# A change to a kernel

A Trainium2 kernel in raw Bass. Each change is traced through the code before it is run; then its result is given, and at the end why.

## The inputs

From the reference program:

~~~python
D_MODEL = 2048
BATCH = 1
SEQ = 512
DEPTH = 1
MLA_V_DIM = 128
MLA_HEADS = (D_MODEL // 2) // MLA_V_DIM
MLA_NOPE_DIM = 128
MLA_ROPE_DIM = 64
MLA_QK_DIM = MLA_NOPE_DIM + MLA_ROPE_DIM
Q_LORA_RANK = 512
KV_LORA_RANK = 512
ROPE_THETA = 10000.0
SWA_HEAD_DIM = 64
SWA_HEADS = (D_MODEL // 2) // SWA_HEAD_DIM
SWA_KV_HEADS = 2
SWA_GROUP = SWA_HEADS // SWA_KV_HEADS
WINDOW = 128
NUM_BUCKETS = 32
MAX_DISTANCE = 128
Q_BLOCK = 128
MIX_WIDTH = MLA_HEADS * MLA_V_DIM + SWA_HEADS * SWA_HEAD_DIM
D_FF = ((-(-8 * D_MODEL // 3)) + 255) // 256 * 256
IN_SIZES = (Q_LORA_RANK, KV_LORA_RANK, MLA_ROPE_DIM,
            SWA_HEADS * SWA_HEAD_DIM, SWA_KV_HEADS * SWA_HEAD_DIM, SWA_KV_HEADS * SWA_HEAD_DIM)
IN_WIDTH = sum(IN_SIZES)
RMS_EPS = 1e-6
NEG_INF = -1e30
kernel_name = "hymba_mla_swa_sink_t5_sandwich"
_drawn_inputs = setup_inputs
def setup_inputs(seed: int = 0) -> dict:
    key = jax.random.key(seed)
    ks = jax.random.split(key, 20)
    f32 = jnp.float32
    def w(k, shape, fan_in):
        return jax.random.normal(k, shape, f32) * fan_in ** -0.5
    def gain(k, shape):
        return 1.0 + 0.05 * jax.random.normal(k, shape, f32)
    x = jax.random.normal(ks[0], (BATCH, SEQ, D_MODEL), f32)
    positions = jnp.broadcast_to(jnp.arange(SEQ, dtype=jnp.int32)[None, :], (BATCH, SEQ))
    return {
        "x": x,
        "positions": positions,
        "g_mix_pre": gain(ks[1], (DEPTH, D_MODEL)),
        "w_in": w(ks[2], (DEPTH, D_MODEL, IN_WIDTH), D_MODEL),
        "g_cq": gain(ks[3], (DEPTH, Q_LORA_RANK)),
        "g_ckv": gain(ks[4], (DEPTH, KV_LORA_RANK)),
        "w_uq": w(ks[5], (DEPTH, Q_LORA_RANK, MLA_HEADS * MLA_QK_DIM), Q_LORA_RANK),
        "w_ukv": w(ks[6], (DEPTH, KV_LORA_RANK, MLA_HEADS * (MLA_NOPE_DIM + MLA_V_DIM)), KV_LORA_RANK),
        "sinks": 0.5 * jax.random.normal(ks[7], (DEPTH, SWA_HEADS), f32),
        "rel_bias": 0.5 * jax.random.normal(ks[8], (NUM_BUCKETS, SWA_HEADS), f32),
        "w_o": w(ks[9], (DEPTH, MIX_WIDTH, D_MODEL), MIX_WIDTH),
        "g_mix_post": gain(ks[10], (DEPTH, D_MODEL)),
        "g_ffn_pre": gain(ks[11], (DEPTH, D_MODEL)),
        "w_gate": w(ks[12], (DEPTH, D_MODEL, D_FF), D_MODEL),
        "w_up": w(ks[13], (DEPTH, D_MODEL, D_FF), D_MODEL),
        "w_down": w(ks[14], (DEPTH, D_FF, D_MODEL), D_FF),
        "g_ffn_post": gain(ks[15], (DEPTH, D_MODEL)),
    }
def setup_inputs(seed=0):
    import zlib
    import numpy as np
    out = dict(_drawn_inputs(seed))
    spreads = {}
    factors = {'sinks': 8.0}
    for name, (base, spread) in spreads.items():
        noise = np.random.default_rng([zlib.crc32(name.encode()), seed]).standard_normal(out[name].shape)
        drawn = base * np.exp(spread * noise) if base else spread * noise
        out[name] = __import__('jax').numpy.asarray(drawn.astype(out[name].dtype))
    for name, factor in factors.items():
        out[name] = (out[name] * factor).astype(out[name].dtype)
    return out
~~~

## The kernel

This version passes the check below. Parts that the changes do not touch are left out, as marked.

~~~python
import math
from contextlib import ExitStack
import numpy as np
import concourse.bass as bass
from concourse import mybir
F32 = mybir.dt.float32
F32R = mybir.dt.float32r
I32 = mybir.dt.int32
ALU = mybir.AluOpType
ACT = mybir.ActivationFunctionType
AX = mybir.AxisListType
P = 128
D = 2048
S = 512
DFF = 5632
TB = S // P
KD = D // P
LORA = 512
KL = LORA // P
# ... lines 20 to 28 left out
EPS = 1e-6
NEG = -1e30
MLA_SCALE = 1.0 / math.sqrt(NOPE + ROPE)
SWA_SCALE = 1.0 / math.sqrt(SWA_DIM)
# ... lines 33 to 45 stand in the diff
Q_OUT = Q_MLA + 2 * PAIRS
# ... lines 47 to 54 left out
PT_W = 512 + 384 + 512
# ... lines 56 to 61 left out
    for _ in range(4):
# ... lines 63 to 69 left out
    half = NUM_BUCKETS // 2
# ... lines 71 to 79 left out
    half = ROPE // 2
    f = np.float32(ROPE_THETA) ** (-np.arange(half, dtype=np.float32) / np.float32(half))
    return np.tile(f.astype(np.float32), P // half)[:, None]
def build(nc, x, positions, g_mix_pre, w_in, g_cq, g_ckv, w_uq, w_ukv, sinks, rel_bias, w_o,
          g_mix_post, g_ffn_pre, w_gate, w_up, w_down, g_ffn_post, buckets, inv_freq, out):
    ctx = ExitStack()
    with ctx:
        base = nc.sbuf_base + 31 & ~31
        def sb(name, kb, shape, dt=F32):
            return nc.alloc_sbuf_tensor_at(name, shape, dt, offset=base + int(kb * 1024))
        def sem(name):
            return ctx.enter_context(nc.semaphore(name))
        assert nc.sbuf_top - base >= int(222.5 * 1024)
# ... lines 93 to 98 stand in the diff
        small = sb("small", 221.5, [P, 112])
        cos_t = sb("cos_t", 50, [P, S])
# ... lines 101 to 109 left out
        gckv, gcq = gains[:, 2 * KD:2 * KD + KL], gains[:, 2 * KD + KL:]
# ... lines 111 to 127 left out
        w_ms, w_y, w_a = (sb(n, 170 + 2 * i, [P, S]) for i, n in enumerate(("w_ms", "w_y", "w_a")))
        rcol0 = sb("rcol0", 176, [P, TB, P])
# ... lines 130 to 147 stand in the diff
        bias_t = [sb(f"bias{b}", kb, [P, 4, 256]) for b, kb in enumerate((206, 154))]
        sp = [sb(f"sp{b}", kb, [P, 4, 256]) for b, kb in enumerate((210, 214, 186, 190))]
        qn = [sb("qn_hi", 70, [P, 2, S], F32R), sb("qn_lo", 74, [P, 2, S], F32R)]
# ... lines 151 to 155 left out
        t_sb = sb("t_sb", 206, [P, S])
        t_a = sb("t_a", 208, [P, S])
# ... lines 158 to 164 stand in the diff
        mixt = [sb(f"mixt{kg}", kb, [P, 2, 2, 4, 256], F32R) for kg, kb in enumerate((150, 166, 134, 118))]
# ... lines 166 to 206 left out
        bank = [pair_[i // 2][:, i % 2, :] for i in range(8)]
# ... lines 208 to 213 left out
        raw_in = [sem(f"raw_in{i}") for i in range(2)]
# ... lines 215 to 232 left out
        sq_added = sem("sq_added")
        s_norm = sem("s_norm")
        hi_ready = sem("hi_ready")
        sumsq_x = sem("sumsq_x")
        root_done = sem("root_done")
        squares = sem("squares")
# ... lines 239 to 243 left out
        s_out = sem("s_out")
        s_low = sem("s_low")
# ... lines 246 to 262 left out
        ukv_hi = sem("ukv_hi")
# ... lines 264 to 286 left out
        lo_ready = sem("lo_ready")
        link_s = sem("link_s")
        brow_ready = sem("brow_ready")
        gain_cols = sem("gain_cols")
        mean_done = sem("mean_done")
        rcol_ready = sem("rcol_ready")
        rrow_ready = sem("rrow_ready")
        act_l = sem("act_l")
        angle_done = sem("angle_done")
        taken = sem("taken")
        normed = sem("normed")
        q_lo = sem("q_lo")
        s_max = sem("s_max")
# ... lines 300 to 302 left out
        r_in = sem("r_in")
        r_done = sem("r_done")
# ... lines 305 to 319 left out
        used = sem("used")
        sumsq_c = sem("sumsq_c")
# ... lines 322 to 324 left out
        s_pv = sem("s_pv")
        m_proj = sem("m_proj")
        r_swap = sem("r_swap")
# ... lines 328 to 342 left out
            return t[:, :].rearrange("p (k n) -> p k n", k=KD)
# ... lines 344 to 351 stand in the diff
                return [(whi[slot][:, :], o_raw[(q - Q_OUT) % 3][:, :], wlo[slot][:, :])]
            if q == Q_KR:
# ... lines 354 to 360 left out
            for c0, w, a in ((0, NOPE, 0), (NOPE, ROPE, 2 * NOPE)):
                hi, lo = (k4(t, 384)[:, :, a:a + 2 * w].rearrange("p k (h n) -> p k h n", h=2)
                          for t in (whi[slot], low_part(q)))
                out_.append((hi, src[:, :, :, c0:c0 + w], lo))
            return out_
# ... lines 366 to 376 stand in the diff
        N_PAIRS = N_KR + PER_PAIR * PAIRS
        N_MIX = N_PAIRS + KD
        N_KG2 = N_PAIRS - 1 + 4
        N_ROTATED = N_KR + PER_PAIR * (PAIRS - 1) + 7
        UNITS = 16
        HALF_PANELS = {2: (0, 0), 4: (1, 0), 8: (0, 1), 12: (1, 1)}
        def split_hi(q, slot):
            if q >= Q_OUT:
                nc.scalar.wait_ge(o_in[(q - Q_OUT) % 3], 16 * ((q - Q_OUT) // 3 + 1))
            else:
                nc.scalar.wait_ge(raw_in[slot], q * 8 if slot == 0 else (q - 1) * 8 + 16)
# ... lines 388 to 394 left out
        def split_lo(q, slot):
            nc.vector.wait_ge(hi_ready, q + 1)
            for hi, src, dst in split_parts(q, slot):
                last = nc.vector.tensor_tensor(dst, src, f(hi), ALU.subtract)
            last.then_inc(lo_ready, 1)
# ... lines 400 to 411 left out
            return bank[3 if h % 2 and h < MLA_HEADS - 1 else 7]
# ... lines 413 to 424 stand in the diff
            half, g, j = i // 16, i // 8 % 2, i % 8
# ... lines 426 to 448 left out
        PLAIN = 7 * (ITERS - 1)
        FORMS = PLAIN + 4
        PLAIN_BLOCKS = ((0, 0, 0), (1, 0, 1), (2, 1, 0), (3, 1, 1))
# ... lines 452 to 520 left out
        LOADS = {}
# ... lines 522 to 747 left out
        def _(pool):
# ... lines 749 to 760 left out
            for b in range(2):
# ... lines 762 to 791 stand in the diff
                                    base=0, pattern=[[-1, P]], channel_multiplier=1).then_inc(made_m, 1)
            for t in mp:
                nc.gpsimd.memset(t[:, 2, 384:512], 0.0).then_inc(made_m, 1)
            for p in range(1, PAIRS):
                pool.wait_ge(r_in, p + 1)
                swap_halves(t_b, t_sb)
            def add_t2_to_b11(half):
                s1, s2, _ = slots(0)
                pool.wait_ge(u_lo, unit_no(0, 0, 2 * half + 1) + 1)
                pool.wait_ge(g_sum, half + 3)
                nc.gpsimd.dma_start(w_slot[s1][half][:, :, :], w_slot[s2][half][:, :, :],
                                    accum_op=ALU.add).then_inc(t3_in[half], 16)
# ... lines 804 to 806 left out
        def _(act):
            def copy_hi(dst, src, scale=None):
                if scale is None:
                    nc.scalar.activation(dst, src, ACT.Copy).then_inc(act_h, 1)
                else:
                    nc.scalar.activation(dst, src, ACT.Copy, scale=scale).then_inc(act_h, 1)
# ... lines 813 to 872 left out
            def transposed_out(u):
                if u >= 2:
                    act.wait_ge(s_pv, u - 1)
                for kb, h in halves(u):
# ... lines 877 to 896 stand in the diff
                    for hd in range(4):
# ... lines 898 to 912 stand in the diff
                    load_band(0)
                if q == Q_SQ + 1:
                    load_band(1)
                for s in panel_windows(q):
# ... lines 917 to 960 stand in the diff
            def exponentials(h):
# ... lines 962 to 967 left out
            def transposed_hi(h):
                if h >= 2:
                    act.wait_ge(m_pv, h - 1)
                for i, (o, w) in enumerate(PT_PARTS):
                    act.wait_ge(m_t, 3 * h + i + 1)
                    nc.scalar.activation(mpt[h % 2][0][:, o:o + w], bank[4 + i][:, 0:w],
                                         ACT.Copy).then_inc(m_hi, 1)
            def head_out(h):
                act.wait_ge(m_pv, h + 1)
                nc.scalar.activation(mix_m[:, h, :], value_bank(h), ACT.Copy).then_inc(m_out, 1)
# ... lines 978 to 989 left out
# ... lines 990 to 995 stand in the diff
                    act.wait_ge(m_pv, 2 * p)
                copy_from(m_proj, proj + 5, vn[0][:, 0:2, :], bank[2].rearrange("p (t n) -> p t n", t=2))
                for hh in range(2):
                    copy_from(r_done, p + 2, qr[hh][64 * hh:64 * hh + 64, :], t_a[64 * hh:64 * hh + 64, :])
                if p == PAIRS - 1:
                    act.wait_ge(s_out, UNITS)
# ... lines 1002 to 1011 left out
                else:
# ... lines 1013 to 1018 stand in the diff
# ... lines 1019 to 1293 left out
        def _(dve):
# ... lines 1295 to 1299 left out
            def sub_lo(dst, src, hi):
                lows[0] += 1
                dve.wait_ge(act_h, lows[0])
                nc.vector.tensor_tensor(dst, src, f(hi), ALU.subtract).then_inc(act_l, 1)
# ... lines 1304 to 1357 left out
            def angles():
                for c in two_pi_pieces():
                    link(nc.vector.scalar_tensor_tensor(out=ang[:, :], in0=kh[:, :], scalar=-2048.0 * c,
                                                        in1=ang[:, :], op0=ALU.mult, op1=ALU.add))
                    link(nc.vector.scalar_tensor_tensor(out=ang[:, :], in0=kk[:, :], scalar=-c, in1=ang[:, :],
# ... lines 1363 to 1380 stand in the diff
                    rows, other = slice(64 * e, 64 * e + 64), slice(64 - 64 * e, 128 - 64 * e)
# ... lines 1382 to 1385 left out
            def value_add(u):
                gh, _, n, _ = unit(u)
                dve.wait_ge(s_low, u + 1)
                for e in range(2):
                    high, low = (t[0:64, 256 * e:256 * e + 256].rearrange("p (c n) -> p c n", c=2)
                                 for t in (bank[7], pv_low))
                    c0 = 2 * (gh % 2)
                    last = nc.vector.tensor_tensor(mix_s[gh // 2][64 * e:64 * e + 64, c0:c0 + 2, P * n:P * n + P],
                                                   high, low, ALU.add)
                last.then_inc(s_out, 1)
            def reciprocal_of(u):
                dve.wait_ge(s_exp, u + 1)
# ... lines 1398 to 1405 stand in the diff
                    if n == 0:
                        dve.wait_ge(band_in[gh % 2], 16 * (gh // 2 + 1))
# ... lines 1408 to 1414 stand in the diff
                    link(last)
                    heads = slice(4 * gh, 4 * gh + 4)
                    nc.vector.scalar_tensor_tensor(out=stat(s, NEGM), in0=stat(s, MAXI), scalar=-SWA_SCALE,
                                                   in1=sink_neg[:, heads], op0=ALU.mult,
                                                   op1=ALU.min).then_inc(s_max, 1)
                    dve.wait_ge(s_max, s + 1)
                    nc.vector.tensor_tensor(stat(s, SINKN), stat(s, NEGM), sink[:, heads],
                                            ALU.add).then_inc(s_sink, 1)
                if 1 <= s < UNITS + 1:
                    reciprocal_of(s - 1)
                if 3 <= s < UNITS + 3:
                    u = s - 3
                    for kb, h in halves(u):
# ... lines 1428 to 1448 stand in the diff
                    nc.vector.tensor_tensor(kraw[64:128, :], kraw[0:64, :], kr_low[0:64, :], ALU.add)
                    nc.vector.tensor_tensor(kraw[0:64, :], kraw[0:64, :], kr_low[0:64, :],
                                            ALU.add).then_inc(taken, 1)
                elif what == "sk":
                    for i in range(4):
                        g, e = i // 2, i % 2
                        last = take(skd[64 * e:64 * e + 64, g, :], slice(64 * g, 64 * g + 64))
                    last.then_inc(taken, 1)
# ... lines 1457 to 1465 stand in the diff
                if q == 2:
                    angles()
                if q == 3:
# ... lines 1469 to 1497 stand in the diff
                if h >= 2:
                    dve.wait_ge(m_t, 3 * (h - 1))
                for i in range(TB):
                    w = P * (i + 1)
                    dve.wait_ge(m_qk, 4 * h + i + 1)
                    nc.vector.tensor_tensor_reduce(
                        mp[h % 2][:, i, 0:w], bank[i][:, 0:w], tri[:, 384 - P * i:512], 1.0, -3e38,
                        ALU.add, ALU.max, stat(h, MAXI)[:, i:i + 1]).then_inc(m_max, 1)
                dve.wait_ge(m_max, 4 * h + 4)
                nc.vector.tensor_scalar(stat(h, NEGM), stat(h, MAXI), -MLA_SCALE, None,
                                        ALU.mult).then_inc(m_neg, 1)
            def probabilities(h):
                dve.wait_ge(m_exp, 4 * h + 4)
                link(nc.vector.reciprocal(stat(h, RECI), stat(h, TOTAL)))
                for i in range(TB):
                    blk = mp[h % 2][:, i, 0:P * (i + 1)]
                    nc.vector.tensor_scalar(blk, blk, stat(h, RECI)[:, i:i + 1], None,
                                            ALU.mult).then_inc(m_norm, 1)
            def transposed_lo(h):
                for i, (o, w) in enumerate(PT_PARTS):
# ... lines 1518 to 1538 stand in the diff
                sub_lo(kn[1][:, 1, :], bank[1], kn[0][:, 1, :])
                sub_lo(vn[1][:, 0:2, :], bank[2].rearrange("p (t n) -> p t n", t=2), vn[0][:, 0:2, :])
# ... lines 1541 to 1967 left out
        def _(pe):
# ... lines 1969 to 1987 left out
            def first_panels(q, k):
                hi, lo = k16(whi[q]), k16(wlo[q])
# ... lines 1990 to 2027 left out
            for k in range(8, KD):
# ... lines 2029 to 2050 stand in the diff
                    last.then_inc(s_qk, 1)
                if 3 <= s < UNITS + 3:
                    u = s - 3
                    if u == 0:
                        pe.wait_ge(taken, Q_SQ + 1)
                    pe.wait_ge(s_norm, u + 1)
                    for kb, h in halves(u):
                        if h >= 3:
                            pe.wait_ge(s_lo, h - 2)
                        for cc in range(2):
                            for e in range(2):
                                o = P * (2 * e + cc)
                                last = nc.tensor.transpose(half_bank(h)[:, o:o + P],
                                                           sp[u % 4][:, 2 * cc + e, P * kb:P * kb + P], ident[:, :])
                        last.then_inc(s_t, 1)
                if s >= 4:
                    u = s - 4
                    gh, g, n, lo = unit(u)
                    if u >= 1:
                        pe.wait_ge(s_out, u)
                    parts = [(kb, h, i) for kb, h in halves(u) for i in range(2)]
                    for m, (kb, h, i) in enumerate(parts):
                        pe.wait_ge(s_lo, h + 1)
                        last = nc.tensor.matmul(bank[7], sv_parts[:, n - 1 + kb, g, :], spt[u % 2][i][:, kb, :],
                                                start=m == 0, stop=m == len(parts) - 1)
                    last.then_inc(s_pv, 1)
            pe.wait_ge(gain_cols, 2)
            for q in range(2, N_IN):
# ... lines 2079 to 2084 stand in the diff
                        nc.tensor.matmul(in_bank(q), hi[:, k, :], act_hi0[:, k, :], start=k == 0, stop=False)
                        last = nc.tensor.matmul(in_bank(q), hi[:, k, :], act_lo0[:, k, :], start=False,
                                                stop=k == KD - 1)
# ... lines 2088 to 2102 stand in the diff
            def rotary_queries(p):
                q = Q_MLA + 2 * p
                pe.wait_ge(lo_ready, q + 1)
                if p:
                    pe.wait_ge(m_max, 4 * (2 * p - 1) + 1)
                hi, lo = k4(whi[q % 2], 384), k4(low_part(q), 384)
                for k in range(KL):
                    r = [w[:, k, 2 * NOPE:384] for w in (hi, lo)]
                    last = three(bank[0], r, (cq[0][:, k, :], cq[1][:, k, :]), k == 0, k == KL - 1)
                last.then_inc(m_proj, 1)
            def queries(p, hh):
# ... lines 2114 to 2119 stand in the diff
                    last = three(bank[1 + hh], (hi[:, k, c0:c0 + P], lo[:, k, c0:c0 + P]),
                                 (cq[0][:, k, :], cq[1][:, k, :]), k == 0, k == KL - 1)
                last.then_inc((m_proj, used)[hh], 1)
            def keys_of(p, hh):
                hi, lo = k4(whi[Q_UKV % 2]), k4(low_part(Q_UKV + 2 * p))
# ... lines 2125 to 2128 left out
                last.then_inc(m_proj, 1)
            def values_of(p, t, b):
                hi, lo = k4(whi[Q_UKV % 2]), k4(low_part(Q_UKV + 2 * p))
# ... lines 2132 to 2135 left out
                if t % 2:
                    last.then_inc((m_proj, used)[t // 2], 1)
            def scores(h):
                p, hh = h // 2, h % 2
                done = N_KR + PER_PAIR * p
                for i in (range(TB) if hh else (0, 1, 3, 2)):
                    if hh:
                        pe.wait_ge(m_max, 4 * (h - 1) + i + 1)
                    elif i < 3:
# ... lines 2145 to 2150 stand in the diff
                pe.wait_ge(act_l, done + 7)
# ... lines 2152 to 2170 left out
            def values(h):
                p, hh = h // 2, h % 2
# ... lines 2173 to 2182 left out
            def out_product(i, k, t):
                half, g, j, cb, kg = o_panel(i)
                q = Q_OUT + i
                hi, lo = k4(whi[q % 2]), k4(wlo[q % 2])
                if i < 8 and j % 2 == 0 and t == 0:
                    pe.wait_ge(act_l, N_KG2 - 3 + k if i == 0 else N_PAIRS + 2 * j + k + 1)
# ... lines 2189 to 2195 left out
            def out_products(i):
                for n, t in ([(k, t) for k in range(4) for t in range(2)] if i % 8 < 6
                             else [(k, t) for t in range(2) for k in range(4)]):
                    last = out_product(i, n, t)
# ... lines 2200 to 2221 stand in the diff
                    pe.wait_ge(m_out, 2 * p - 1)
                else:
                    pe.wait_ge(s_out, UNITS)
# ... lines 2225 to 2231 left out
                else:
                    pe.wait_ge(lo_ready, Q_OUT + 1)
# ... lines 2234 to 2390 left out
~~~

## The check

Each version is built for the chip and then run in the instruction-level simulator with its race detector on. The run must end, and the outputs must be finite and agree with the reference within bounds. A version can fail by a data race, a semaphore race, a deadlock, NaN or inf, wrong values, a read of memory that it has not written, or a refusal by the build. The simulator fills memory that was never written with NaN and refuses most reads of bytes that still belong to an earlier tile. The race detector takes semaphore waits and drains, with what follows from them, as order. Queue order serves between TensorE's matmuls and transposes, except in the row-tile case below; on another engine it does not order a compute instruction's write after an earlier compute instruction's read, whatever the distance. It also counts as data races, when nothing orders them, two engines on one PSUM bank and 32-partition quadrant, reads included; two matmuls from different row tiles of one tiling mode into one bank and quadrant; and two Pool instructions in which different Q7 cores both read or both write the same 16 partitions, the cores being counted from each operand's start partition. A wait on an engine's compute instruction covers its earlier compute instructions. Most reads of SBUF or PSUM bytes last written under another tensor's name are refused, padding included.

## Change 1, to the kernel above

~~~diff
--- before.py
+++ after.py
@@ -33,13 +33,15 @@
 C_Q, C_KV, C_KR, C_SQ = 0, 512, 1024, 1088
 C_SK = C_SQ + SWA_HEADS * SWA_DIM
 C_SV = C_SK + 128
-IN_PANELS = ([("ckv", j, C_KV + P * j) for j in range(KL)] + [("cq", j, C_Q + P * j) for j in range(KL)]
-             + [("kr", 0, C_KR), ("sk", 0, C_SK), ("sv", 0, C_SV)]
-             + [("sq", j, C_SQ + P * j) for j in range(8)])
+IN_PANELS = ([("cq", j, C_Q + P * j) for j in range(KL)] + [("sk", 0, C_SK), ("sv", 0, C_SV)]
+             + [("sq", j, C_SQ + P * j) for j in range(8)]
+             + [("ckv", j, C_KV + P * j) for j in range(KL)] + [("kr", 0, C_KR)])
 N_IN = len(IN_PANELS)
 Q_KR = [what for what, _, _ in IN_PANELS].index("kr")
 Q_SQ = [what for what, _, _ in IN_PANELS].index("sq")
 Q_UNITS = Q_SQ + 2
+Q_CKV = [what for what, _, _ in IN_PANELS].index("ckv")
+LATENT_AT = (KL, Q_KR)
 PAIRS = MLA_HEADS // 2
 Q_MLA = N_IN
 Q_UKV = Q_MLA + 1
@@ -93,6 +95,7 @@
         raw = [sb(f"raw{i}", 8 * i, [P, 2048]) for i in range(2)]
         whi = [sb(f"whi{i}", 16 + 8 * i, [P, 2048], F32R) for i in range(2)]
         wlo = [sb(f"wlo{i}", 32 + 8 * i, [P, 2048], F32R) for i in range(2)]
+        wlo_ckv = sb("wlo_ckv", 178, [P, 2048], F32R)
         wlo_raw = [sb(f"wlo_raw{i}", 8 * i, [P, 2048], F32R) for i in range(2)]
         ident = sb("ident", 220, [P, P])
         ones = sb("ones", 221, [P, P])
@@ -130,18 +133,19 @@
         rrow0 = sb("rrow0", 160, [P, S])
         ckv = [sb("ckv_hi", 118, [P, KL, S], F32R), sb("ckv_lo", 126, [P, KL, S], F32R)]
         cq = [sb("cq_hi", 134, [P, KL, S], F32R), sb("cq_lo", 142, [P, KL, S], F32R)]
-        craw = [sb("craw_kv", 150, [P, KL, S]), sb("craw_q", 162, [P, KL, S])]
+        craw = [sb("craw_q", 142, [P, KL, S]), sb("craw_kv", 126, [P, KL, S])]
+        latent = (cq, ckv)
         skd = sb("skd", 150, [P, 2, S])
         svt = sb("svt", 154, [P, S])
         kraw = sb("kraw", 158, [P, S])
         kr_low = sb("kr_low", 156, [P, S])
         sqt = sb("sqt", 176, [P, S])
-        sq_sum = sb("sq_sum", 204, [P, S])
+        sq_sum = [sb("sq_sum_q", 204, [P, S]), sb("sq_sum_kv", 150, [P, S])]
         sq = [sb(f"sq{i}", 150 + 2 * i, [P, S]) for i in range(2)]
         sq_parts = [sb(f"sq_parts{i}", 162 + 8 * i, [P, 4, S], F32R) for i in range(2)]
         sk_parts = [sb("sk_hi", 178, [P, 2, S], F32R), sb("sk_lo", 182, [P, 2, S], F32R)]
         sv_parts = sb("sv_parts", 194, [P, TB, 2, P], F32R)
-        mix_s = [sb("mix_s0", 198, [P, 4, S]), sb("mix_s1", 102, [P, 4, S])]
+        mix_s = [sb("mix_s0", 198, [P, 4, S]), sb("mix_s1", 162, [P, 4, S])]
         pv_low = sb("pv_low", 48, [P, 512])
         spt = [[sb(f"spt{b}_hi", 32 + 8 * b, [P, 2, 512], F32R), sb(f"spt{b}_lo", 36 + 8 * b, [P, 2, 512], F32R)]
                for b in range(2)]
@@ -158,7 +162,7 @@
         t_b = sb("t_b", 210, [P, S])
         kr_a = sb("kr_a", 174, [P, S])
         kr_b = sb("kr_b", 176, [P, S])
-        mpt = [[sb("mpt0_hi", 110, [P, PT_W], F32R), sb("mpt0_lo", 162, [P, PT_W], F32R)],
+        mpt = [[sb("mpt0_hi", 110, [P, PT_W], F32R), sb("mpt0_lo", 102, [P, PT_W], F32R)],
                [sb("mpt1_hi", 186, [P, PT_W], F32R), sb("mpt1_lo", 191.5, [P, PT_W], F32R)]]
         kr = [sb("kr_hi", 218, [P, S], F32R), sb("kr_lo", 158, [P, S], F32R)]
         mp = [sb(f"mp{b}", 170 + 8 * b, [P, TB, S]) for b in range(2)]
@@ -344,8 +348,10 @@
         def k4(t, n=512):
             return t[:, 0:4 * n].rearrange("p (k n) -> p k n", k=4)
         def in_place(q):
-            return Q_SQ + 1 <= q <= Q_UKV
+            return Q_SQ + 1 <= q <= Q_UKV and q not in (Q_KR, Q_KR - 1)
         def low_part(q):
+            if q == Q_KR - 1:
+                return wlo_ckv
             return wlo_raw[q % 2] if in_place(q) else wlo[q % 2]
         def split_parts(q, slot):
             if q >= Q_OUT:
@@ -366,11 +372,10 @@
         def f(ap):
             return ap.bitcast(F32)
         N_H0 = KD
-        N_CKV = N_H0 + KL
-        N_CQ = N_CKV + KL
-        N_SK = N_CQ + 1
-        N_SV = N_SK + 2
-        N_KR = N_SV
+        N_CQ = N_H0 + KL
+        N_SV = N_CQ + 2
+        N_CKV = N_SV + KL
+        N_KR = N_CKV + 1
         PER_PAIR = 8
         PROJ = 5
         PT_PARTS = ((0, 512), (512, 384), (896, 512))
@@ -413,12 +418,18 @@
         def mix_chunk(c):
             return mix_m[:, c, :] if c < 8 else mix_s[c // 4 - 2][:, c % 4, :]
         def in_bank(q):
-            return bank[7 if q == 1 else (0, 1, 5)[q % 3] if q <= Q_SQ else q % 2]
+            return bank[7 if q == 1 else (0, 1, 5)[q % 3] if q <= Q_SQ else 3 if q == Q_KR else q % 2]
+        def latent_bank(n):
+            return bank[2 - n]
         def panel_windows(q):
-            return (2 * (q - Q_UNITS), 2 * (q - Q_UNITS) + 1) if q >= Q_UNITS else ()
-        FIRST_LATE = 2 * (N_IN - Q_UNITS)
-        def score_bank(s, hd):
-            return bank[(2 if s < FIRST_LATE else s % 2 * 2) + hd // 2]
+            if q < Q_UNITS:
+                return ()
+            return (UNITS + q - Q_KR + 3,) if q >= Q_KR - 1 else (2 * (q - Q_UNITS), 2 * (q - Q_UNITS) + 1)
+        def windows_at(q, k):
+            at_k = (12,) if q == Q_KR else (6, 12)
+            return [s for s, k_ in zip(panel_windows(q), at_k) if k_ == k]
+        def score_bank(hd):
+            return bank[2 + hd // 2]
         def chunk_bank(c):
             return bank[1 + c % CHUNK_BANKS]
         def o_panel(i):
@@ -762,30 +773,37 @@
                 pool.wait_ge(made, 5 + b)
                 make(nc.gpsimd.memset(turn[64 * b:64 * b + 32, :], -1.0))
             pool.wait_ge(made, 7)
-            for latent in range(2):
-                for j in range(1, KL):
-                    pool.wait_ge(squares, KL * latent + j + 1)
-                    if j > 1:
-                        pool.wait_ge(sq_added, (KL - 1) * latent + j - 1)
-                    nc.gpsimd.tensor_tensor(sq_sum[:, :], sq_sum[:, :], sqt[:, :], ALU.add).then_inc(sq_added, 1)
-            pool.wait_ge(sumsq_c, 2)
+            def add_squares(n, j):
+                pool.wait_ge(squares, KL * n + j + 1)
+                if j > 1:
+                    pool.wait_ge(sq_added, (KL - 1) * n + j - 1)
+                nc.gpsimd.tensor_tensor(sq_sum[n][:, :], sq_sum[n][:, :], sqt[:, :], ALU.add).then_inc(sq_added, 1)
+            for j in range(1, KL):
+                add_squares(0, j)
+            pool.wait_ge(sumsq_c, 1)
             def swap_halves(dst, src):
                 for b in range(4):
                     to = b + 1 - 2 * (b % 2)
                     nc.gpsimd.dma_start(dst[32 * to:32 * to + 32, :],
                                         src[32 * b:32 * b + 32, :]).then_inc(r_swap, 16)
-            pool.wait_ge(taken, Q_KR + 1)
-            swap_halves(kr_b, kraw)
             for u in range(UNITS):
+                if u == UNITS - 1:
+                    add_squares(1, 1)
                 lo = unit(u)[3]
                 pool.wait_ge(s_reci, u + 1)
                 blk = sp[u % 4][:, :, lo:256]
                 nc.gpsimd.tensor_tensor(blk, blk, stat(u, RECI).unsqueeze(2).broadcast_to([P, 4, 256 - lo]),
                                         ALU.mult).then_inc(s_norm, 1)
+            add_squares(1, 2)
+            add_squares(1, 3)
+            pool.wait_ge(sumsq_c, 2)
+            pool.wait_ge(taken, Q_KR + 1)
+            swap_halves(kr_b, kraw)
             pool.wait_ge(r_in, 1)
             swap_halves(t_b, t_sb)
             pool.wait_ge(s_out, UNITS)
             pool.wait_ge(used, N_IN)
+            pool.wait_ge(r_done, 1)
             nc.gpsimd.memset(tri[:, :], 0.0).then_inc(made_m, 1)
             pool.wait_ge(made_m, 1)
             nc.gpsimd.affine_select(out=tri[:, 384:512], in_=tri[:, 384:512], compare_op=ALU.is_ge, fill=NEG,
@@ -877,20 +895,14 @@
                     act.wait_ge(s_t, h + 1)
                     nc.scalar.activation(spt[u % 2][0][:, kb, :], half_bank(h), ACT.Copy).then_inc(s_hi, 1)
             def window(s):
-                def value_out():
-                    if s >= 4:
-                        u = s - 4
-                        act.wait_ge(s_pv, u + 1)
-                        if u:
-                            act.wait_ge(s_out, u)
-                        nc.scalar.activation(pv_low[0:64, :], bank[7][64:128, :], ACT.Copy).then_inc(s_low, 1)
                 if 3 <= s < UNITS + 3:
                     transposed_out(s - 3)
-                if s == UNITS + 1:
-                    act.wait_ge(raw_in[Q_UKV % 2], 8 * Q_UKV)
-                    act.wait_ge(used, Q_UKV - 1)
-                    nc.scalar.activation(whi[Q_UKV % 2][:, 0:1024], raw[Q_UKV % 2][:, 0:1024],
-                                         ACT.Copy).then_inc(ukv_hi, 1)
+                if s >= 4:
+                    u = s - 4
+                    act.wait_ge(s_pv, u + 1)
+                    if u:
+                        act.wait_ge(s_out, u)
+                    nc.scalar.activation(pv_low[0:64, :], bank[7][64:128, :], ACT.Copy).then_inc(s_low, 1)
                 if s < UNITS:
                     gh, _, n, lo = unit(s)
                     act.wait_ge(s_max, s + 1)
@@ -898,15 +910,26 @@
                         nc.scalar.activation(sp[s % 4][:, hd, lo:256], sp[s % 4][:, hd, lo:256], ACT.Exp,
                                              bias=stat(s, NEGM)[:, hd:hd + 1], scale=SWA_SCALE,
                                              accum_out=stat(s, TOTAL)[:, hd:hd + 1])
-                        if hd == 1:
-                            value_out()
                     act.wait_ge(s_sink, s + 1)
                     nc.scalar.activation(stat(s, SINKE), stat(s, SINKN), ACT.Exp).then_inc(s_exp, 1)
                     if n == 3 and gh + 2 < 4:
                         load_band(gh + 2)
-                else:
-                    value_out()
-            for q in range(N_IN):
+            def latent_square(q):
+                what, j, _ = IN_PANELS[q]
+                n = ("cq", "ckv").index(what)
+                act.wait_ge(taken, q + 1)
+                if j > 1:
+                    act.wait_ge(sq_added, (KL - 1) * n + j - 1)
+                nc.scalar.activation((sqt if j else sq_sum[n])[:, :], craw[n][:, j, :],
+                                     ACT.Square).then_inc(squares, 1)
+            def latent_root(n):
+                act.wait_ge(mean_done, n + 2)
+                nc.scalar.activation(w_y[:, :], w_ms[:, :], ACT.Sqrt).then_inc(root_done, 1)
+            def latent_hi(n):
+                for i in range(KL):
+                    act.wait_ge(normed, KL * n + i + 1)
+                    copy_hi(latent[n][0][:, i, :], craw[n][:, i, :])
+            for q in range(Q_KR):
                 what, j, _ = IN_PANELS[q]
                 if q == Q_SQ:
                     act.wait_ge(rows_out, 16)
@@ -917,44 +940,35 @@
                     window(s)
                 if what == "sq":
                     split_queries_hi(j)
-                if 0 < q < N_IN - 1:
+                if what == "ckv" and q < Q_KR - 1:
+                    latent_square(q)
+                if q > 0:
                     split_hi(q + 2, q % 2)
-                if what in ("ckv", "cq"):
-                    act.wait_ge(taken, q + 1)
-                    n = q // KL
-                    if j == 0 and n:
-                        act.wait_ge(sumsq_c, n)
-                    if j > 1:
-                        act.wait_ge(sq_added, (KL - 1) * n + j - 1)
-                    nc.scalar.activation((sqt if j else sq_sum)[:, :], craw[n][:, j, :],
-                                         ACT.Square).then_inc(squares, 1)
+                if what == "cq" or q == Q_KR - 1:
+                    latent_square(q)
                 if q == 2:
                     act.wait_ge(angle_done, 1)
                     act.wait_ge(made, 7)
                     nc.scalar.activation(sin_t[:, :], ang[:, :], ACT.Sin, scale=turn).then_inc(sines, 1)
                     nc.scalar.activation(kk[:, :], ang[:, :], ACT.Sin, scale=0.5).then_inc(sines, 1)
-                if q in (KL, 2 * KL):
-                    n = q // KL - 1
-                    act.wait_ge(mean_done, n + 2)
-                    nc.scalar.activation(w_y[:, :], w_ms[:, :], ACT.Sqrt).then_inc(root_done, 1)
-                    for i in range(KL):
-                        act.wait_ge(normed, KL * n + i + 1)
-                        copy_hi((ckv, cq)[n][0][:, i, :], craw[n][:, i, :])
+                if q == LATENT_AT[0]:
+                    latent_root(0)
+                    latent_hi(0)
                 if what == "sk":
                     act.wait_ge(taken, q + 1)
                     copy_hi(sk_parts[0][:, :, :], skd[:, :, :])
-                if what == "sv":
-                    act.wait_ge(r_done, 1)
-                    copy_hi(kr[0][:, :], kraw[:, :])
-                if q == N_IN - 8:
+                if q == Q_SQ:
                     act.wait_ge(sv_t, 1)
                     copy_hi(sv_parts[:, :, :, 0:64], bank[4].rearrange("p (b g d) -> p b g d", b=TB, g=2))
+            latent_root(1)
+            window(UNITS + 3)
+            latent_hi(1)
             act.wait_ge(used, N_IN)
-            for s in range(FIRST_LATE, UNITS + 4):
-                window(s)
-                if s == UNITS + 2:
-                    nc.scalar.activation(whi[Q_UKV % 2][:, 1024:2048], raw[Q_UKV % 2][:, 1024:2048],
-                                         ACT.Copy).then_inc(hi_ready, 1)
+            act.wait_ge(raw_in[Q_UKV % 2], 8 * Q_UKV)
+            for half in range(2):
+                a = slice(1024 * half, 1024 * half + 1024)
+                nc.scalar.activation(whi[Q_UKV % 2][:, a], raw[Q_UKV % 2][:, a],
+                                     ACT.Copy).then_inc((ukv_hi, hi_ready)[half], 1)
             def copy_from(waited, value, dst, b):
                 act.wait_ge(waited, value)
                 copy_hi(dst, b)
@@ -990,6 +1004,8 @@
             for p in range(PAIRS):
                 q, proj = Q_MLA + 2 * p, PROJ * p
                 split_hi(q + 2, q % 2)
+                if p == 0:
+                    copy_from(r_done, 1, kr[0][:, :], kraw[:, :])
                 copy_from(m_proj, proj + 3, kn[0][:, 0, :], bank[0])
                 copy_from(m_proj, proj + 4, kn[0][:, 1, :], bank[1])
                 if p:
@@ -1013,6 +1029,7 @@
                     mix_hi(3)
                     split_hi(Q_OUT + 2, Q_OUT % 2)
                     act.wait_ge(m_out, 4)
+                    act.wait_ge(act_l, N_PAIRS + 8)
                     mix_hi(0)
                     split_hi(Q_OUT + 3, (Q_OUT + 1) % 2)
                 head_out(2 * p + 1)
@@ -1363,18 +1380,20 @@
                                                         op0=ALU.mult, op1=ALU.add))
                 nc.vector.tensor_scalar(ang[:, :], ang[:, :], 3.1415925, -3.1415925, ALU.min,
                                         ALU.max).then_inc(angle_done, 1)
+            def latent_mean(n):
+                dve.wait_ge(sumsq_c, n + 1)
+                nc.vector.tensor_scalar(w_ms[:, :], latent_bank(n), 1.0 / LORA, EPS, ALU.mult,
+                                        ALU.add).then_inc(mean_done, 1)
             def latent_norm(n):
-                dve.wait_ge(sumsq_c, n + 1)
-                nc.vector.tensor_scalar(w_ms[:, :], bank[2 + n], 1.0 / LORA, EPS, ALU.mult,
-                                        ALU.add).then_inc(mean_done, 1)
                 dve.wait_ge(root_done, n + 2)
                 link(inverse_root(w_ms[:, :], w_y[:, :], w_y[:, :], w_a[:, :], w_a[:, :], w_y[:, :]))
                 for i in range(KL):
                     nc.vector.scalar_tensor_tensor(out=craw[n][:, i, :], in0=craw[n][:, i, :],
-                                                   scalar=(gckv, gcq)[n][:, i:i + 1], in1=w_y[:, :],
+                                                   scalar=(gcq, gckv)[n][:, i:i + 1], in1=w_y[:, :],
                                                    op0=ALU.mult, op1=ALU.mult).then_inc(normed, 1)
+            def latent_lo(n):
                 for i in range(KL):
-                    sub_lo((ckv, cq)[n][1][:, i, :], craw[n][:, i, :], (ckv, cq)[n][0][:, i, :])
+                    sub_lo(latent[n][1][:, i, :], craw[n][:, i, :], latent[n][0][:, i, :])
             def split_queries_lo(j):
                 dve.wait_ge(q_hi, j + 1)
                 for e in range(2):
@@ -1398,8 +1417,6 @@
                 link(nc.vector.tensor_tensor(stat(u, MAXI), stat(u, TOTAL), stat(u, SINKE), ALU.add))
                 nc.vector.reciprocal(stat(u, RECI), stat(u, MAXI)).then_inc(s_reci, 1)
             def window(s):
-                if s >= 5:
-                    value_add(s - 5)
                 if s < UNITS:
                     gh, _, n, lo = unit(s)
                     dve.wait_ge(s_qk, s + 1)
@@ -1408,7 +1425,7 @@
                     if s >= 4:
                         dve.wait_ge(s_t, halves(s - 4)[-1][1] + 1)
                     for hd in range(4):
-                        scores = score_bank(s, hd).rearrange("p (e k) -> p e k", e=2)[:, hd % 2, lo:256]
+                        scores = score_bank(hd).rearrange("p (e k) -> p e k", e=2)[:, hd % 2, lo:256]
                         last = nc.vector.tensor_tensor_reduce(
                             sp[s % 4][:, hd, lo:256], scores, bias_t[gh % 2][:, hd, lo:256], 1.0, -3e38,
                             ALU.add, ALU.max, stat(s, MAXI)[:, hd:hd + 1])
@@ -1428,21 +1445,46 @@
                         dve.wait_ge(s_hi, h + 1)
                         nc.vector.tensor_tensor(spt[u % 2][1][:, kb, :], half_bank(h),
                                                 f(spt[u % 2][0][:, kb, :]), ALU.subtract).then_inc(s_lo, 1)
+                if s >= 4:
+                    value_add(s - 4)
             def rotate(src, n, a, b, dst):
                 link(nc.vector.tensor_tensor(a[:, :], src, cos_t[:, :], ALU.mult))
                 dve.wait_ge(r_swap, 64 * (n + 1))
                 link(nc.vector.tensor_tensor(b[:, :], b[:, :], sin_t[:, :], ALU.mult))
                 nc.vector.tensor_tensor(dst[:, :], a[:, :], b[:, :], ALU.add).then_inc(r_done, 1)
+            def first_values_lo(half):
+                dve.wait_ge(*((ukv_hi, 1), (hi_ready, Q_UKV + 1))[half])
+                slot, a = Q_UKV % 2, slice(1024 * half, 1024 * half + 1024)
+                nc.vector.tensor_tensor(low_part(Q_UKV)[:, a], raw[slot][:, a], f(whi[slot][:, a]),
+                                        ALU.subtract).then_inc((ukv_hi, lo_ready)[half], 1)
+            def rotary_in(p):
+                dve.wait_ge(m_proj, PROJ * p + 1)
+                nc.vector.tensor_copy(t_sb[:, :], bank[0]).then_inc(r_in, 1)
+            def queries_lo(hh):
+                sub_lo(qn[1][:, hh, :], bank[1 + hh], qn[0][:, hh, :])
             for q in range(N_IN):
                 what, j, _ = IN_PANELS[q]
                 b = in_bank(q)
-                for s in panel_windows(q):
+                if q == Q_KR:
+                    split_lo(Q_MLA, Q_MLA % 2)
+                    latent_mean(1)
+                    latent_norm(1)
+                for i, s in enumerate(panel_windows(q)):
                     window(s)
+                    if i == 0 and q < Q_KR:
+                        split_lo(q + 1, (q + 1) % 2)
+                if q == Q_KR:
+                    latent_lo(1)
+                    first_values_lo(0)
+                    first_values_lo(1)
+                    rotary_in(0)
+                    queries_lo(0)
+                    queries_lo(1)
                 def take(dst, rows=slice(0, P)):
                     return nc.vector.tensor_tensor(dst, b[rows, :], rrow0[rows, :], ALU.mult)
                 dve.wait_ge(used, q + 1)
                 if what in ("ckv", "cq"):
-                    take(craw[q // KL][:, j, :]).then_inc(taken, 1)
+                    take(craw[("cq", "ckv").index(what)][:, j, :]).then_inc(taken, 1)
                 elif what == "kr":
                     link(take(kr_low[0:64, :], slice(64, 128)))
                     link(take(kraw[0:64, :], slice(0, 64)))
@@ -1457,9 +1499,11 @@
                 elif what == "sv":
                     take(svt[:, :]).then_inc(taken, 1)
                 else:
+                    if j == 0:
+                        dve.wait_ge(act_l, N_CQ + 1)
                     take(sq[j % 2][:, :]).then_inc(taken, 1)
                     split_queries_lo(j)
-                if 0 < q < N_IN - 1:
+                if 0 < q < Q_UNITS - 1:
                     split_lo(q + 2, q % 2)
                 if q == 1:
                     turns()
@@ -1469,29 +1513,15 @@
                     dve.wait_ge(sines, 2)
                     link(nc.vector.tensor_tensor(kk[:, :], kk[:, :], kk[:, :], ALU.mult))
                     link(nc.vector.tensor_scalar(cos_t[:, :], kk[:, :], -2.0, 1.0, ALU.mult, ALU.add))
-                if q in (KL, 2 * KL):
-                    latent_norm(q // KL - 1)
+                if q == LATENT_AT[0]:
+                    latent_mean(0)
+                    latent_norm(0)
+                    latent_lo(0)
                 if what == "sk":
                     sub_lo(sk_parts[1][:, :, :], skd[:, :, :], sk_parts[0][:, :, :])
-                if what == "sv":
-                    rotate(kraw[:, :], 0, kr_a, kr_b, kraw)
-                    sub_lo(kr[1][:, :], kraw[:, :], kr[0][:, :])
-                if q == N_IN - 8:
+                if q == Q_SQ:
                     sub_lo(sv_parts[:, :, :, 64:128], bank[4].rearrange("p (b g d) -> p b g d", b=TB, g=2),
                            sv_parts[:, :, :, 0:64])
-            def first_values_lo(half):
-                slot, a = Q_UKV % 2, slice(1024 * half, 1024 * half + 1024)
-                nc.vector.tensor_tensor(low_part(Q_UKV)[:, a], raw[slot][:, a], f(whi[slot][:, a]),
-                                        ALU.subtract).then_inc((ukv_hi, lo_ready)[half], 1)
-            for s in range(FIRST_LATE, UNITS + 4):
-                window(s)
-                if s == UNITS + 1:
-                    dve.wait_ge(ukv_hi, 1)
-                    first_values_lo(0)
-                if s == UNITS + 2:
-                    dve.wait_ge(hi_ready, Q_UKV + 1)
-                    first_values_lo(1)
-            value_add(UNITS - 1)
             def maxima(h):
                 if h == 0:
                     dve.wait_ge(made_m, 4)
@@ -1518,21 +1548,16 @@
                     dve.wait_ge(m_hi, 3 * h + i + 1)
                     nc.vector.tensor_tensor(mpt[h % 2][1][:, o:o + w], bank[4 + i][:, 0:w],
                                             f(mpt[h % 2][0][:, o:o + w]), ALU.subtract).then_inc(m_lo, 1)
-            def rotary_in(p):
-                dve.wait_ge(m_proj, PROJ * p + 1)
-                nc.vector.tensor_copy(t_sb[:, :], bank[0]).then_inc(r_in, 1)
-            def queries_lo(hh):
-                sub_lo(qn[1][:, hh, :], bank[1 + hh], qn[0][:, hh, :])
             def mix_lo(kg):
                 for k in range(4):
                     sub_lo(mixt[kg][:, :, 1, k, :], mix_chunk(4 * kg + k).rearrange("p (h n) -> p h n", h=2),
                            mixt[kg][:, :, 0, k, :])
-            rotary_in(0)
-            queries_lo(0)
-            queries_lo(1)
             for p in range(PAIRS):
                 q = Q_MLA + 2 * p
                 split_lo(q + 2, q % 2)
+                if p == 0:
+                    rotate(kraw[:, :], 0, kr_a, kr_b, kraw)
+                    sub_lo(kr[1][:, :], kraw[:, :], kr[0][:, :])
                 sub_lo(kn[1][:, 0, :], bank[0], kn[0][:, 0, :])
                 dve.wait_ge(r_in, p + 1)
                 rotate(t_sb[:, :], p + 1, t_a, t_b, t_a)
@@ -2029,22 +2054,23 @@
                 first_panels(1, k)
             def latent_sum(n):
                 pe.wait_ge(sq_added, (KL - 1) * (n + 1))
-                nc.tensor.matmul(bank[2 + n], ones[:, :], sq_sum[:, :], start=True, stop=True).then_inc(sumsq_c, 1)
+                if n:
+                    pe.wait_ge(taken, Q_KR)
+                nc.tensor.matmul(latent_bank(n), ones[:, :], sq_sum[n][:, :], start=True,
+                                 stop=True).then_inc(sumsq_c, 1)
             def window(s):
                 if s < UNITS:
                     gh, g, n, lo = unit(s)
                     if n == 0:
                         pe.wait_ge(q_lo, 2 * gh + 2)
                     if s == 0:
-                        pe.wait_ge(mean_done, 3)
+                        pe.wait_ge(mean_done, 2)
                         pe.wait_ge(act_l, N_SV)
-                    if s == FIRST_LATE:
-                        pe.wait_ge(taken, N_IN)
-                    elif s:
-                        pe.wait_ge(s_max, s if s < FIRST_LATE else s - 1)
+                    else:
+                        pe.wait_ge(s_max, s)
                     keys = slice(P * n - P + lo, P * n + P)
                     for hd in range(4):
-                        dst = score_bank(s, hd).rearrange("p (e k) -> p e k", e=2)[:, hd % 2, lo:256]
+                        dst = score_bank(hd).rearrange("p (e k) -> p e k", e=2)[:, hd % 2, lo:256]
                         q_both = sq_parts[gh % 2][:, hd, P * n:P * n + P]
                         nc.tensor.matmul(dst, q_both, sk_parts[0][:, g, keys], start=True, stop=False)
                         last = nc.tensor.matmul(dst, q_both, sk_parts[1][:, g, keys], start=False, stop=True)
@@ -2079,6 +2105,8 @@
                 pe.wait_ge(lo_ready, q + 1)
                 if q >= 3:
                     pe.wait_ge(taken, q - 2 if q <= Q_SQ else q - 1)
+                if q == Q_KR:
+                    pe.wait_ge(s_max, UNITS)
                 hi, lo = k16(whi[q % 2]), k16(low_part(q))
                 for k in range(KD):
                     if q == Q_KR:
@@ -2088,15 +2116,17 @@
                     else:
                         last = three(in_bank(q), (hi[:, k, :], lo[:, k, :]), (act_hi0[:, k, :], act_lo0[:, k, :]),
                                      k == 0, k == KD - 1)
-                    if q >= Q_UNITS and k in (7, 13):
-                        window(panel_windows(q)[k // 13])
+                    for s in windows_at(q, k):
+                        window(s)
+                    if q == Q_KR and k == 6:
+                        latent_sum(1)
                     if q == 2 and k == 7:
                         norm_row(rcol0, 1)
                 last.then_inc(used, 1)
-                if q in (KL, 2 * KL):
-                    latent_sum(q // KL - 1)
-                if q == N_IN - 8:
-                    pe.wait_ge(taken, N_IN - 8)
+                if q == LATENT_AT[0]:
+                    latent_sum(0)
+                if q == Q_SQ:
+                    pe.wait_ge(taken, Q_SQ)
                     for t in range(TB):
                         last = nc.tensor.transpose(bank[4][:, P * t:P * t + P], svt[:, P * t:P * t + P], ident[:, :])
                     last.then_inc(sv_t, 1)
@@ -2114,6 +2144,8 @@
                 q = Q_MLA + 2 * p
                 if p:
                     pe.wait_ge(m_max, 4 * (2 * p - 1) + 2 + hh)
+                elif hh == 0:
+                    pe.wait_ge(mean_done, 3)
                 hi, lo = k4(whi[q % 2], 384), k4(low_part(q), 384)
                 for k in range(KL):
                     c0 = NOPE * hh
@@ -2145,6 +2177,8 @@
                         pe.wait_ge(act_l, done + 3 + i)
                     elif h:
                         pe.wait_ge(m_out, h)
+                    else:
+                        pe.wait_ge(taken, N_IN)
                     w = max(256, P * (i + 1))
                     three(bank[i][:, 0:w], [qn[m][:, hh, P * i:P * i + P] for m in range(2)],
                           [kn[m][:, hh, 0:w] for m in range(2)], True, False)
@@ -2200,22 +2234,18 @@
                     if i % 8 >= 6 and (n, t) == (3, 0):
                         last.then_inc(o_bank, 1)
                 last.then_inc(used, 1)
-            for s in range(FIRST_LATE, UNITS + 4):
-                if s == UNITS + 1:
-                    pe.wait_ge(s_max, UNITS)
-                    rotary_queries(0)
-                if s == UNITS + 2:
-                    queries(0, 0)
-                if s == UNITS + 3:
-                    queries(0, 1)
-                window(s)
+            rotary_queries(0)
+            queries(0, 0)
+            queries(0, 1)
             for p in range(PAIRS):
+                queries_split = N_KR + PER_PAIR * p if p else N_CKV
+                pe.wait_ge(act_l, queries_split)
                 pe.wait_ge(lo_ready, Q_MLA + 2 * p + 2)
                 pe.wait_ge(r_in, p + 1)
                 keys_of(p, 0)
-                pe.wait_ge(act_l, N_KR + PER_PAIR * p + 1)
+                pe.wait_ge(act_l, queries_split + 1)
                 keys_of(p, 1)
-                pe.wait_ge(act_l, N_KR + PER_PAIR * p + 2)
+                pe.wait_ge(act_l, queries_split + 2)
                 values_of(p, 0, bank[2])
                 values_of(p, 1, bank[2])
                 if p:
~~~

### Trace

1. Hunks, in order.
 - Panels reordered: cq 0-3, sk 4, sv 5, sq 6-13, ckv 14-17, kr 18. `N_IN`=19, `Q_SQ`=6, `Q_UNITS`=8, `Q_KR`=18, `LATENT_AT`=(4, 18), `Q_MLA`=19, `Q_UKV`=20.
 - Buffers: new `wlo_ckv` at 178; moved `craw`, second `sq_sum` at 150, `mix_s1` to 162, `mpt0_lo` to 102.
 - `in_place`/`low_part`: 17 uses `wlo_ckv`; for 18 `low_part` returns `wlo[0]`.
 - `act_l` constants; `in_bank(18)`=3; `latent_bank` 2 and 1; windows 0-19 now all lie inside panels 8-18; `score_bank` fixed at 2 and 3.
 - Pool: `add_squares` split, kr swap moved after the unit loop, a new `r_done` wait.
 - ACT: window 19, latent 1, the `Q_UKV` split and the kr copy moved; new `act_l` wait before `mix_hi(0)`.
 - DVE: `split_lo` moved; latent 1, `rotary_in(0)` and `queries_lo` now precede the kr take; the kr rotation sits in pair 0.
 - PE: windows at k 6 and 12, latent sum inside panel 18, new waits.

2. Windows. Panel 8 gives (0, 1), panel 15 (14, 15), panel 16 (16, 17), 17 gives 16+17-18+3=18, 18 gives 19. All 20 occur once. Window 0 needs `q_lo` 2 (sq 0 and 1, panels 6 and 7), `mean_done` 2 and `act_l` 22, all produced by DVE before panel 8's take.

3. PSUM. Panels 0-6 use banks 0,7,5,0,1,5,0; panel 6 waits `taken` 4, so panel 3's bank 0 is free. Panel 7 uses bank 1 after `taken` 6, panel 8 bank 0 after `taken` 7. Panel 18 writes bank 3 after `s_max` 16. `latent_sum(1)` writes bank 1 after `pe.wait_ge(taken, Q_KR)`, which frees panel 17's bank. `queries(0, 0)` then writes bank 1 after `mean_done` 3. These close.

4. Low parts over shared bytes. `wlo_ckv` covers 178-186, the `sk_parts`. It is written by `split_lo(17)` after DVE window 16; DVE window 15 had waited `s_qk` 16, so the last key reads ended. `wlo[0]` (32-40), which `low_part(18)` returns, covers `spt[0]`, last used by unit 14. `split_lo(18)` follows DVE window 18, whose `value_add(14)` waits `s_low` 15, itself behind `s_pv` 15. Unit 15 uses `spt[1]`. Both close.

5. `sq_sum_kv` at 150 lies on `sq[0]` and `skd`. ACT writes it after `taken` 15; DVE's `split_queries_lo(6)` precedes that. The first `sq` take now waits `act_l` 21, the sk subtraction, so `skd` is free. `craw` lies exactly on the low latent tiles and is subtracted in place.

6. `mix_s1` at 162-170 lies on `sq_parts[0]`. Its first write is `value_add(8)` in DVE window 12, after `s_qk` 13; gh 2's scores ended at 12. It also lies under `mixt[0]` (150-166). The new wait `N_PAIRS + 8` corresponds to the last low subtraction of group 3, as `out_product`'s `N_PAIRS + 2*j + k + 1` with j=2, k=3 gives +8. Where `tri` stands is left out, so nothing is claimed about it.

7. Does the panel-18 knot deadlock? DVE performs `split_lo(19)` (ACT's `split_hi(19)` is in iteration 17), then waits `sumsq_c` 2. PE's `latent_sum(1)` at k=6 needs `sq_added` 6 and `taken` 18. Pool's `add_squares(1, 1)` needs `squares` 6 from ACT iteration 15; unit 15's norm follows, then the other two adds. ACT iteration 17 runs window 18 first and needs `s_norm` 16, which Pool gives before `add_squares(1, 2)`. ACT then takes the root, and window 19 gets `s_pv` 16 from k=12. DVE finishes the norm, `value_add(15)` and `latent_lo(1)`. `first_values_lo` waits for ACT, which waits `used` 19, the end of panel 18, with no demand on the kr take. `rotary_queries(0)` then needs only `lo_ready` 20. Printed lines show no cycle.

8. `act_l` for pair 0: ckv ends at 26, the two queries are 27 and 28, kr is 29, first keys 30. `N_KR`=27, so `done + 3` is 30, and `queries_split` 26, +1 and +2 match. The counts agree.

9. The moved swaps share `r_swap`. Is the wait for kr still met only by kr's increments? Pool now runs:
`pool.wait_ge(taken, Q_KR + 1)`, `swap_halves(kr_b, kraw)`, `pool.wait_ge(r_in, 1)`, `swap_halves(t_b, t_sb)`.
Each swap issues four DMAs, each with `.then_inc(r_swap, 16)`, 64 per swap.
The consumer is `rotate`: `dve.wait_ge(r_swap, 64 * (n + 1))`, thus 64 for kr and 128 for the first pair.

10. Formerly DVE ran the kr `rotate`, and so its wait for 64, at the sv panel, long before `rotary_in(0)` raised `r_in`. Pool's `r_in` wait therefore kept the second swap behind the completion of the first. Now DVE executes `rotary_in(0)` at the top of q=18, before `dve.wait_ge(used, q + 1)` and the kr take that raises `taken` to 19. When Pool passes `taken` 19, `r_in` is already 1. Its wait holds nothing, and all eight DMAs are issued with no completion wait between the swaps.

11. Could DVE have consumed 64 before the second swap is issued? After the take, DVE does `split_lo(21)` and then `rotate(kraw[:, :], 0, ...)`; no line makes Pool wait on that rotation. The new `pool.wait_ge(r_done, 1)` stands after `swap_halves(t_b, t_sb)` and guards only `tri` and `mp`.

12. Does the Pool queue itself order the completions? The Trainium skill's DMA page says it does not: engines finish independently, and two DMAs in flight on one semaphore can fill a count before the earlier one has landed. So `r_swap` 64 can be reached with increments of the t DMAs before all four kr DMAs have landed. DVE would then read `kr_b` in `b[:, :] * sin_t` while a block is still arriving. The wait of 64 is met by different increments; `kr_b` may also be read unordered, a consequence of the same fault.

13. Later swaps: for p ≥ 1 Pool waits `r_in` p+1, and DVE's preceding rotation consumed 64(p+1) first, so only the first two overlap.

14. Ranking: the banks, aliases and counts traced hold, and no deadlock appears before this point. The `r_swap` overlap follows from fixed program order on DVE and Pool. Forecast: the version is rejected for a semaphore race on `r_swap` at the kr rotation's wait for 64, with the `kr_b` data race as its companion.

Verdict before the run: it fails with a semaphore race (chance of passing: 5 in 100).

### Result

The version failed with a data race.

~~~text
RaceCondition: Single-core race (core 0)
READ(kraw_91) without proper synchronization with prior op WRITE(kraw_91) which is DVE instruction #399, but this READ is only synchronized with DVE instructions through #397.
Prior Instruction I-4625 : DVE TensorTensor out=[dt.float32@kraw_91_set:[[512, 64], [1, 512]]] in=[dt.float32@kraw_91_set:[[512, 64], [1, 512]], dt.float32@kr_low_92_set:[[512, 64], [1, 512]]] op=AluOpType.add  update:S[taken]++1
Current Instruction I-4629 : DVE TensorTensor out=[dt.float32@kr_a_129_set:[[512, 128], [1, 512]]] in=[dt.float32@kraw_91_set:[[512, 128], [1, 512]], dt.float32@cos_t_61_set:[[512, 128], [1, 512]]] op=AluOpType.mult  update:S[link_s]++1
~~~

## Trying a fix

The message says that the read of `kraw` in I-4629, the `cos_t` multiplication of `rotate`, is synchronized with DVE only through #397, while I-4625, DVE #399, wrote `kraw` and raised `taken`. In panel 18 the two closing additions carry no `link`. After them DVE runs `split_lo(21)`, whose waits do not cover #399, then `rotate(kraw[:, :], 0, kr_a, kr_b, kraw)`, whose `r_swap` wait follows that read. The new panel order, with kr last and the rotation moved from the sv branch to pair 0, set this off. DVE must wait for `taken` 19 before it reads, as it waits for `r_in` before the rotation of `t_sb`. The separate `r_swap` fault of steps 9 to 12 remains: Pool must hold the second swap until `r_done` 1, so its wait moves up.

~~~diff
--- before.py
+++ after.py
@@ -801,8 +801,8 @@
             swap_halves(kr_b, kraw)
             pool.wait_ge(r_in, 1)
+            pool.wait_ge(r_done, 1)
             swap_halves(t_b, t_sb)
             pool.wait_ge(s_out, UNITS)
             pool.wait_ge(used, N_IN)
-            pool.wait_ge(r_done, 1)
             nc.gpsimd.memset(tri[:, :], 0.0).then_inc(made_m, 1)
             pool.wait_ge(made_m, 1)
@@ -1557,4 +1557,5 @@
                 split_lo(q + 2, q % 2)
                 if p == 0:
+                    dve.wait_ge(taken, Q_KR + 1)
                     rotate(kraw[:, :], 0, kr_a, kr_b, kraw)
                     sub_lo(kr[1][:, :], kraw[:, :], kr[0][:, :])
~~~

The wait for `taken` 19 covers both final additions, since a wait on #399 covers #398. With `r_done` 1 ahead of the second swap, only the four kr transfers can make up `r_swap` 64. The kr rotation needs nothing from the second swap, so the moved wait closes no visible cycle, and it still precedes the `tri` and `mp` memsets. The risk is a later fault in the moved buffers, chiefly `mix_s1` beside tiles whose places are left out. Chance of passing: 74 in 100.

The patched version passed the check.

The run confirms that the two waits together pass; the patched version was not run on a chip. The `taken` wait cures the reported race. The `r_done` hunk was not tested alone. "Pool must hold the second swap until `r_done` 1" is too strong: the landing of the first swap would do, so Pool could wait for its 64 `r_swap` increments. The stricter wait also orders the second swap after the kr rotation. "DVE must wait for `taken` 19" is too strong as well: any wait that covers #399 before the read would do.

## Why change 1 failed

In the check's terms, a wait or drain must order a DVE read after a DVE write. Before the change more than one chain gave it. In the kr panel itself `latent_norm(1)` ran after the two additions: DVE raised `normed`, ACT waited for it before `copy_hi`, and DVE's `sub_lo` waited behind `act_h`. The sk panel gave it again: ACT's `act.wait_ge(taken, q + 1)`, then `copy_hi`, then DVE's `sub_lo` behind `act_h`. The change put both ahead of the kr take.

The Trainium skill's Vector engine page says DRAIN does not make such a read safe, though one intervening DVE op removed the stale reads measured. Subtractions of `split_lo` intervene, so likely only the checker objects. On that reading the `taken` wait serves the check alone, while the `r_done` wait removes an overlap that a chip could meet.

The trace in hindsight. Step 11 stopped short. It named the sequence "After the take, DVE does `split_lo(21)` and then `rotate(kraw[:, :], 0, ...)`" but asked only whether Pool waited. Steps 10 to 12 followed `kr_b`; none asked what ordered DVE's own write of `kraw` before the read, and the waits that had stood between the kr take and the removed sv-panel rotation were not listed. The printed code pointed to the gap before the run; part of `split_hi`, lines 388 to 394, is left out, and the message settles that no wait behind `split_lo(21)` covers #399.

The `r_swap` overlap of steps 9 to 12 follows from the printed lines: the second swap's increments are ordered neither after DVE's wait for 64 nor after the first swap's increments. The failing run stopped before that wait, so it was not reported. The patched version does not have the overlap, since Pool's wait for `r_done` 1 now stands before the second swap. Step 14's forecast of a semaphore race was false: it ranked the overlap first, although `rotate` meets the unordered `kraw` read earlier.

To carry over. When a same-engine consumer is moved next to its producer, list the waits that stood between them at the old place, including those that came through another engine, and check that one of them, or a new one, covers the write before the consumer's first read. Between TensorE's matmuls and transposes the check accepts queue order, except for two matmuls from different row tiles of one tiling mode into one bank and quadrant.
